# A change to a kernel

A Trainium2 kernel in raw Bass. Each change is traced through the code before it is run; then its result is given, and at the end why.

## The inputs

From the reference program:

~~~python
D_MODEL = 1024
BATCH = 1
SEQ = 512
DEPTH = 2
GRID_W = 64
CTX_LEN = 256
D_MIX = D_MODEL
HEAD_DIM = 64
POOL_GROUPS = 4
POOL_WINDOWS = (2, 4, 8, 16)
POOL_DIM = D_MIX // 4
POOL_GROUP_DIM = POOL_DIM // POOL_GROUPS
NA_HEADS = (D_MIX - POOL_DIM) // 2 // HEAD_DIM
NA_DIM = NA_HEADS * HEAD_DIM
NA_KH = 8
NA_KW = 16
RET_HEADS = (D_MIX - POOL_DIM - NA_DIM) // HEAD_DIM
RET_DIM = RET_HEADS * HEAD_DIM
RET_CHUNK = 128
D_FF = 2816
CONV_W = 3
ROPE_BASE = 10000.0
ROT_QUARTER = HEAD_DIM // 4
EPS = 1e-6
NEG_INF = -1e30
IN_SIZES = (POOL_DIM, NA_DIM, NA_DIM, NA_DIM, RET_DIM, RET_DIM, RET_DIM, RET_DIM)
IN_DIM = sum(IN_SIZES)
SPLIT_POINTS = tuple(int(s) for s in np.cumsum(IN_SIZES)[:-1])
DEPTH_2 = 1
MEM_TOKENS = 256
MLA_HEADS = 8
MLA_NOPE = 64
MLA_ROPE = 32
MLA_V = 64
MLA_Q_RANK = 256
MLA_KV_RANK = 128
Q_BLOCK = 128
HY_WIDTH = D_MODEL - MLA_HEADS * MLA_V
HY_ORDER = 2
HY_DIRS = 2
HY_BANDS = 16
HY_EMB = 1 + 2 * HY_BANDS
HY_FFN = 64
HY_TARGET = 1e-2
OFF_Q = 0
def setup_inputs(seed=0):
    out = dict(first_inputs(seed))
    for name, value in second_inputs(seed + 1).items():
        if name != "x":
            out[name + "_2"] = value
    return out
def setup_inputs(seed=0):
    import zlib
    import numpy as np
    out = dict(_drawn_inputs(seed))
    spreads = {}
    factors = {'norm1_g': 3.088,
     'na_rpb': 8.0,
     'ret_gn_g': 7.065,
     'norm2_g': 2.959,
     'conv_b': 2.903,
     'q_norm_g_2': 3.444,
     'hy_freq_2': 5.769,
     'attn_out_g_2': 3.779,
     'hy_out_g_2': 3.539,
     'cross_norm_g_2': 8.0,
     'mem_norm_g_2': 8.0,
     'ffn_norm_g_2': 2.827,
     'b_route_group_2': 23.953,
     'b_route_expert_2': 14.23,
     'final_norm_g_2': 7.795}
    for name, (base, spread) in spreads.items():
        noise = np.random.default_rng([zlib.crc32(name.encode()), seed]).standard_normal(out[name].shape)
        drawn = base * np.exp(spread * noise) if base else spread * noise
        out[name] = __import__('jax').numpy.asarray(drawn.astype(out[name].dtype))
    for name, factor in factors.items():
        out[name] = (out[name] * factor).astype(out[name].dtype)
    return out
~~~

## The kernel

This version passes the check below. Parts that the changes do not touch are left out, as marked.

~~~python
import contextlib
import dataclasses
import math
import numpy as np
import concourse.bass as bass
from concourse import mybir
from concourse.alu_op_type import AluOpType as ALU
F32 = mybir.dt.float32
F32R = mybir.dt.float32r
ACT = mybir.ActivationFunctionType
AX = mybir.AxisListType.X
P = 128
D = 1024
KT = D // P
S = 512
CTX = 256
T = S + CTX
DEPTH = 2
# ... lines 19 to 21 left out
HEAD = 64
# ... lines 23 to 27 left out
STRIP = 2048
RING = 3
# ... lines 30 to 37 left out
MOD_FIRST = 2 * D // 256
MOD_STRIPS = DEPTH * 6 * D // 256
MOD_CONTEXT, MOD_SECOND = 24, 32
# ... lines 41 to 43 left out
CONVOLVED_AHEAD = 10
POOL, NAQ, NAK, RQ, RK, GATE, NAV, RV, NPX = 0, 2, 5, 8, 11, 14, 17, 20, 23
MIXED = (0, 1, 2, 3, 4, 8, 9, 10)
MQ, MKV, MKR, HY = 0, 2, 3, 4
def strip_plan():
    plan = []
    r = np.arange
    off = np.cumsum([0, 256, 384, 384, 384, 384, 384, 384, 384])
    feature = np.concatenate([r(off[i], off[i + 1]) for i in (0, 1, 2, 4, 5, 7, 3, 6)])
    modulation = [(("w_mod", l), r(D), r(c, c + 256)) for l in range(DEPTH) for c in range(0, 6 * D, 256)]
# ... lines 54 to 60 stand in the diff
            plan.append((("w_up", l), r(D), np.concatenate([r(m * P, m * P + P), D_FF + r(m * P, m * P + P)])))
        for c in range(0, D, P):
            for half in range(2):
                plan.append((("w_down", l), r(half * 1408, half * 1408 + 1408), r(c, c + P)))
    plan.append((("w_in_2", 0), r(D), r(0, 256)))
    plan.append((("w_in_2", 0), r(D), r(256, 416)))
    for c in range(0, 1536, 256):
        plan.append((("w_in_2", 0), r(D), 416 + r(c, c + 256)))
    plan.append((("w_uq_2", 0), r(256), r(768)))
    nope = np.concatenate([h * 128 + r(64) for h in range(MLA_HEADS)])
    plan.append((("w_ukv_2", 0), r(128), np.concatenate([nope, nope + 64])))
# ... lines 72 to 80 left out
WIDTH = [len(rows) // P * len(cols) for _, rows, cols in PLAN]
# ... lines 82 to 85 left out
class Columns:
    def __init__(self):
        self.at, self.n = {}, 0
    def add(self, name, count):
        self.at[name] = self.n
# ... lines 91 to 160 left out
        first = q < 80
# ... lines 162 to 202 left out
def pack_bias(rpb):
    out = np.empty((DEPTH, 3, 4, 2, P, 256), np.float32)
    for i in range(4):
# ... lines 206 to 213 left out
        out[:, :, i] = picked.reshape(DEPTH, 3, 2, P, 256)
    return out.transpose(0, 1, 2, 4, 3, 5).reshape(DEPTH * 12, P, 512)
def lay_out(x):
    x = {k: np.asarray(v) for k, v in x.items()}
    out = dict(constants())
    stream = np.zeros((STRIPS, P, STRIP), np.float32)
    for i, ((name, l), rows, cols) in enumerate(PLAN):
# ... lines 221 to 226 stand in the diff
    experts[:, :, 2 * STRIP:] = x["w_down_2"][0].reshape(EXPERTS, 2, P, D).transpose(0, 2, 1, 3).reshape(EXPERTS, P, STRIP)
    out["experts"] = experts
    out["last_gain"] = np.broadcast_to(x["final_norm_g_2"], (P, D))
# ... lines 230 to 232 left out
    out["tokens"] = np.concatenate([x["x"][0].T.reshape(KT, P, S), x["ctx"][0].T.reshape(KT, P, CTX)], axis=2).transpose(1, 0, 2)
    out["memory"] = x["mem_2"][0].T.reshape(KT, P, 256).transpose(1, 0, 2)
    route = np.concatenate([x["w_route_group_2"][0], x["w_route_expert_2"][0]], axis=1)
    out["route"] = np.zeros((P, KT, 64), np.float32)
    out["route"][:, :, 0:36] = route.reshape(KT, P, 36).transpose(1, 0, 2)
# ... lines 238 to 241 left out
class Signal:
    def __init__(self, nc, name):
        self.sem = nc.alloc_semaphore(name)
        self.base = self.n = 0
    def up(self, by=1):
        self.n += by
        return self.sem
    def at(self, k):
        return self.base + k
# ... lines 251 to 255 left out
def settle(engine, instruction, signal):
    instruction.then_inc(signal.up(), 1)
    engine.wait_ge(signal.sem, signal.now())
class Unit:
    def __init__(self, need, weight, tiles, partitions, width, rows=None, first=0, onto=False, carry=False):
        self.need, self.weight, self.tiles, self.rows, self.onto, self.carry = need, weight, tiles, rows, onto, carry
        self.partitions, self.width, self.first = partitions, width, first
        self.pieces = [(a, b) for a, b in ((first, min(first + width, 512)), (512, first + width)) if a < b]
class Deferred:
    def __init__(self, b, l, which, need_ctx, squares, rstd, rooms):
        self.b, self.l, self.which = b, l, which
        self.first = 0 if need_ctx else CTX
        self.width = T if need_ctx else S
        self.squares, self.rstd = tiles_in(self.width, squares)[0:4], rstd[:, 0:self.width]
        self.rooms = rooms
        self.segments = [(0, S, CTX - self.first, 0)] + ([(S, T, 0, 1)] if need_ctx else [])
        self.area, self.offset = b.ps[:, 3072:4096], self.first
        shift = 0 if which == 0 else 3 * KT
        self.shift = lambda k: b.mods[:, l, :, shift + k]
    def high(self, act, k):
        room = self.rooms[k][1]
        for a, z, to, s in self.segments:
            act.activation(self.b.rounded(room[:, to:to + z - a]), self.b.h[:, k, a:z], ACT.Identity,
                           scale=self.b.gains[:, self.l, s, self.which, k:k + 1])
# ... lines 280 to 282 left out
        for a, z, to, s in self.segments:
# ... lines 284 to 287 left out
    def square(self, act, k):
        squared, added = self.b.sig("squared"), self.b.sig("squares_added")
# ... lines 290 to 292 left out
        act.activation(dst, self.b.h[:, k, 0:self.width], ACT.Square).then_inc(squared.up(), 1)
    def add_squares(self, dve):
        squared, added = self.b.sig("squared"), self.b.sig("squares_added")
        total = self.squares[0]
        for k in range(1, KT):
            dve.wait_ge(squared.sem, squared.at(k + 1))
# ... lines 299 to 306 left out
    def on_scalar(self, act):
        for k in range(KT):
            self.square(act, k)
        self.root(act, self.area)
    def on_vector(self, dve):
        self.add_squares(dve)
        self.invert(dve)
# ... lines 314 to 319 left out
    def root(self, act, area):
        summed, rooted = self.b.sig("summed"), self.b.sig("rooted")
        act.wait_ge(summed.sem, summed.at(1))
        act.activation(self.rstd, area[:, 0:self.width], ACT.Sqrt, scale=1.0 / D, bias=EPS).then_inc(rooted.up(), 1)
    def invert(self, dve):
        rooted, vstep = self.b.sig("rooted"), self.b.sig("vector_step")
# ... lines 326 to 341 left out
class FilterFeatures:
    def __init__(self, b):
        self.b = b
        self.h = tiles_in(S, b.big[:, 16384:17408])
        b.features = self.h[1]
        self.steps = b.h[0:64, 0:2, S:T]
        self.done, self.ready, self.sined = b.sig("features_done"), b.sig("reduced"), b.sig("sined")
    def on_tensor(self, pe, i):
        b = self.b
        if i == 2:
            pe.wait_ge(b.hyena_landed, 64)
            pe.matmul(b.bank(1)[0:64, :], b.v("w1", 0, 64)[0:33, :], b.work[0:33, 10240:10240 + S], start=True, stop=True).then_inc(self.done.up(), 1)
        if i == 5:
            pe.wait_ge(self.sined.sem, self.sined.at(1))
            pe.matmul(b.bank(3)[0:64, :], b.v("w2", 0, 64)[0:64, :], self.h[0][0:64, :], start=True, stop=True).then_inc(self.done.up(), 1)
    def on_vector(self, dve, i):
        b, vstep = self.b, self.b.sig("vector_step")
        if i == 0:
            dve.memset(self.h[1][64:65, :], 1.0)
        if i in (2, 5):
            n = i // 5
            value = self.h[n][0:64, :]
            dve.wait_ge(self.done.sem, self.done.at(n + 1))
            settle(dve, dve.tensor_scalar(value, b.bank(1 + 2 * n)[0:64, :], b.v("hy_f", n)[0:64, :], b.v("hy_f", 2 + n)[0:64, :], ALU.add, ALU.mult), vstep)
            b.sine(dve, value.rearrange("p (a c) -> p a c", a=2), self.steps, vstep).then_inc(self.ready.up(), 1)
    def on_scalar(self, act, i):
        b = self.b
        if i == 2:
            act.wait_ge(b.hyena_landed, 64)
            decay = b.work[:, 8192:10240]
            act.activation(decay, decay, ACT.Abs)
        if i in (3, 6):
            n = i // 6
            act.wait_ge(self.ready.sem, self.ready.at(n + 1))
            act.activation(self.h[n][0:64, :], self.h[n][0:64, :], ACT.Sin).then_inc(self.sined.up(), 1)
class PairNorm:
    offset = 0
    def __init__(self, b, rooms, totals, passing, rstd, first_rstd):
        self.b, self.rooms, self.totals, self.passing, self.rstd, self.first_rstd = b, rooms, totals, passing, rstd, first_rstd
        self.areas = [b.bank(6), b.bank(7)]
# ... lines 382 to 389 left out
    def on_scalar(self, act):
        b = self.b
        squared, added, varied, rooted = b.sig("squared"), b.sig("squares_added"), b.sig("varied"), b.sig("rooted")
        for n in range(2 * KT):
            k, which = divmod(n, 2)
            if n >= 4:
                act.wait_ge(added.sem, added.at(n - 3))
            dst = self.totals[which] if k == 0 else self.passing[which]
            act.activation(dst, b.x[:, k, :], ACT.Square, scale=b.v("final_g", k) if which else 1.0).then_inc(squared.up(), 1)
        for which, root in ((1, self.rstd), (0, self.first_rstd)):
            act.wait_ge(varied.sem, varied.at(2))
            act.activation(root, root, ACT.Sqrt).then_inc(rooted.up(), 1)
# ... lines 402 to 410 left out
    def on_vector(self, dve):
        b = self.b
        squared, added, varied, rooted, vstep = b.sig("squared"), b.sig("squares_added"), b.sig("varied"), b.sig("rooted"), b.sig("vector_step")
        for n in range(2, 2 * KT):
            k, which = divmod(n, 2)
            dve.wait_ge(squared.sem, squared.at(n + 1))
            if n >= 4:
                dve.wait_ge(added.sem, added.at(n - 3))
            total = self.totals[which]
            dve.tensor_tensor(total, total, self.passing[which], ALU.add).then_inc(added.up(), 1)
        dve.wait_ge(b.sig("summed").sem, b.sig("summed").at(1))
        settle(dve, dve.tensor_scalar(self.first_rstd, self.areas[0], 1.0 / D, EPS, ALU.mult, ALU.add), varied)
        settle(dve, dve.tensor_scalar(self.rstd, self.first_rstd, EPS, None, ALU.mult), vstep)
        settle(dve, dve.scalar_tensor_tensor(out=self.rstd, in0=self.areas[1], scalar=1.0 / D, in1=self.rstd, op0=ALU.mult, op1=ALU.add), varied)
        dve.wait_ge(rooted.sem, rooted.at(1))
        settle(dve, dve.reciprocal(self.rstd, self.rstd), vstep)
# ... lines 427 to 430 left out
class OutputNorm:
    offset = 0
    def __init__(self, b, rooms, root):
        self.b, self.rooms, self.root = b, rooms, root
# ... lines 435 to 447 left out
    def on_scalar(self, act):
        pass
    def on_vector(self, dve):
        pass
    def before(self, pe, i):
        pass
class MemoryNorm:
    offset = 0
    def __init__(self, b, rooms, memory, squares, rstd, token_rstd):
        self.b, self.rooms, self.memory, self.squares, self.rstd, self.token_rstd = b, rooms, memory, squares, rstd, token_rstd
        self.areas = [b.bank(7, 256), b.bank(6)]
        self.token_area = b.bank(7)[:, 256:258]
# ... lines 460 to 464 left out
        return act.activation(self.b.rounded(self.rooms[k][1]), value, ACT.Identity, scale=gain)
# ... lines 466 to 480 left out
    def on_scalar(self, act):
        b = self.b
        act.wait_ge(b.sig("summed").sem, b.sig("summed").at(1))
        for root, area in ((self.rstd[0], self.areas[0]), (self.token_rstd, self.token_area), (self.rstd[1], self.areas[1])):
            act.activation(root, area, ACT.Sqrt, scale=1.0 / D, bias=EPS).then_inc(b.sig("rooted").up(), 1)
    def on_vector(self, dve):
        b = self.b
        for n, root in enumerate((self.rstd[0], self.token_rstd)):
            dve.wait_ge(b.sig("rooted").sem, b.sig("rooted").at(n + 1))
            settle(dve, dve.reciprocal(root, root), b.sig("vector_step"))
# ... lines 491 to 501 left out
class ModulationProducts:
    def __init__(self, b, first, count, bank, partial, resident=None):
        self.b, self.first, self.count, self.partial, self.resident = b, first, count, partial, resident
        assert count <= 16
        self.partial_ps = bank[:, 0:256]
        self.sums_ps = b.bank(2, 256) if resident else bank[:, 256:512]
        self.copied, self.summed = b.sig("partial_copied"), b.sig("partial_summed")
    def products(self, pe, n):
        b = self.b
        if self.resident:
            strip, landed = self.resident[n]
            pe.wait_ge(landed, 16)
        else:
            strip = b.strip(pe, len(b.freed_at))
        at = 2 * n
# ... lines 517 to 526 left out
    def copy(self, act):
        act.wait_ge(self.b.done.sem, self.end)
        act.activation(self.partial, self.partial_ps, ACT.Copy).then_inc(self.copied.up(), 1)
# ... lines 530 to 534 left out
    def finish(self, dve):
        b, vstep = self.b, self.b.sig("vector_step")
        dve.wait_ge(self.summed.sem, self.summed.at(1))
        ps = self.sums_ps[:, 0:64].rearrange("p (t n s) -> p n t s", t=2, s=2)
        pairs = lambda a: a.rearrange("p (n t) -> p n t", t=2)
        for l in range(DEPTH):
            a = max(2 * self.first, l * 48)
            z = min(2 * (self.first + self.count), (l + 1) * 48)
            for s in range(2):
                if a < z:
                    settle(dve, dve.tensor_tensor(pairs(b.mods[:, l, s, a - l * 48:z - l * 48]), ps[:, a // 2 - self.first:z // 2 - self.first, :, s],
                                                  pairs(b.v(("b_mod", l), a - l * 48, z - a)), ALU.add), vstep)
                for which, name, m in ((0, "norm1_g", 1), (1, "norm2_g", 4)):
# ... lines 548 to 553 stand in the diff
        self.signals = {}
        self.twins = {}
        def alloc(name, cols, twin=False):
            at = (nc.sbuf_base + 31) // 32 * 32
            area = nc.alloc_sbuf_tensor(name, [P, cols], F32)[:, :]
# ... lines 559 to 562 left out
        self.h = alloc("h", KT * T).rearrange("p (k t) -> p k t", k=KT)
        self.xn = alloc("xn", KT * (T + 2), twin=True)
        self.big = alloc("big", 17664, twin=True)
# ... lines 566 to 569 left out
        self.mods = alloc("mods", DEPTH * 2 * 48).rearrange("p (l s m) -> p l s m", l=DEPTH, s=2)
        self.gains = alloc("gains", DEPTH * 2 * 2 * KT).rearrange("p (l s n k) -> p l s n k", l=DEPTH, s=2, n=2)
        self.small = alloc("small", 128)
        self.work = alloc("work", 10872, twin=True)
        self.ps = nc.alloc_psum_tensor("ps", [P, 4096], F32)[:, :]
        self.ident = self.base[:, 0:P]
        self.ones = self.base[:, P:2 * P]
# ... lines 577 to 585 left out
        self.cond = self.work[:, 10376:10872].rearrange("p (k s) -> p k s", k=KT)
        self.cond_kept = self.small[:, 104:120].rearrange("p (k s) -> p k s", k=KT)
# ... lines 588 to 593 left out
        self.landed = [nc.alloc_semaphore(f"strip_landed_{i}") for i in range(RING)]
        self.done = self.sig("product_done")
        self.joined = None
    def sig(self, name):
        if name not in self.signals:
            self.signals[name] = Signal(self.nc, name)
        return self.signals[name]
# ... lines 601 to 615 left out
    def v(self, name, i=0, n=1):
        a = VEC[name] + i
        return self.vec[:, a:a + n]
    def bank(self, b, width=512, rows=P, first=0):
        return self.ps[first:first + rows, b * 512:b * 512 + width]
# ... lines 621 to 627 stand in the diff
                sp.wait_ge(self.done.sem, self.freed_at[i - RING])
# ... lines 629 to 634 stand in the diff
        a = (i % RING) * STRIP
        return self.ring[:, a:a + WIDTH[i]]
    def rounded(self, area):
        return self.twins[area.tensor.name][:, area.offset:area.offset + area.shape[1]]
# ... lines 639 to 642 left out
    def split_ahead(self, count, first=None):
        views = []
        first = len(self.freed_at) if first is None else first
# ... lines 646 to 650 left out
    def high_ahead(self, act, views):
        strip_high = self.sig("strip_high")
        for n, value, high in views:
            self.split_high(act, self.strip(act, n), high).then_inc(strip_high.up(), 1)
# ... lines 655 to 667 left out
    def strips_freed(self, count):
        self.freed_at += [self.done.now()] * count
    def load(self, items):
        landed = self.sig("inputs_landed")
        with self.stage() as block:
            @block.scalar
            def _(act):
                for dst, src in items:
                    act.dma_start(dst, src).then_inc(landed.up(16), 16)
                act.wait_ge(landed.sem, landed.now())
# ... lines 678 to 684 stand in the diff
        strip_high, strip_low = self.sig("strip_high"), self.sig("strip_low")
        slots = 8 // banks_each
        ahead, self.ahead = self.ahead, 0
        last_unit = {s: i for i, u in enumerate(units) for s in u.need}
# ... lines 689 to 691 left out
        total = strips + following_strip
        offset = deferred.offset if deferred else 0
# ... lines 694 to 720 left out
        with self.stage() as block:
            @block.tensor
            def _(pe):
                seen_strips, seen_tiles = 0, 0
                self.keep_multiplying(pe, self.bank(7), waiting[0])
                for i, u in enumerate(units):
# ... lines 727 to 734 left out
                    for j, tile in enumerate(u.tiles):
# ... lines 736 to 742 left out
                        if tile >= seen_tiles:
                            seen_tiles = tile + 1
                            if seen_tiles > tiles_ahead:
                                pe.wait_ge(tile_low.sem, tile_low.at(seen_tiles - tiles_ahead))
# ... lines 747 to 757 left out
                if waiting[1]:
                    oldest = len(units) - slots
                    pe.wait_ge(taken.sem, taken.at(evicted[oldest]))
                    self.keep_multiplying(pe, self.bank(oldest % slots * banks_each), waiting[1])
            @block.sync
# ... lines 763 to 769 stand in the diff
                block.gpsimd(gpsimd)
            @block.vector
            def _(dve):
                def take(i):
                    if not units[i].carry:
                        dve.wait_ge(done.sem, ends[i])
                        finish(dve, i, place(i)).then_inc(taken.up(), 1)
                    if after:
                        after(dve, i)
                    if beside:
# ... lines 780 to 789 left out
                def split_tile(k):
# ... lines 791 to 793 left out
                    (deferred.low(dve, k) if deferred else self.split_low(dve, *sources[k])).then_inc(tile_low.up(), 1)
                split_order(split_strip, split_tile, lambda: deferred.on_vector(dve), take)
            @block.scalar
            def _(act):
                def split_strip(s):
                    if s >= 2:
                        act.wait_ge(done.sem, self.freed_at[first + s - 2])
                    strip = self.strip(act, first + s)
# ... lines 802 to 807 left out
                def split_tile(k):
                    if release:
                        release(act, k)
                    (deferred.high(act, k) if deferred else self.split_high(act, *sources[k])).then_inc(tile_high.up(), 1)
# ... lines 812 to 820 left out
    def attention(self, heads, nq, width, depth, q, k, v, outs, scale, tmp, modulation=None, prefetch=None, ahead=0, normed_pairs=None, paired=None,
# ... lines 822 to 826 left out
        vstep = self.sig("vector_step")
        n_out = len(outs(0))
        units = heads * nq
# ... lines 830 to 839 left out
        squared, summed = self.sig("squared"), self.sig("summed")
# ... lines 841 to 853 left out
        with self.stage() as block:
            @block.tensor
            def _(pe):
                def sum_pair(p):
                    pe.wait_ge(squared.sem, squared.at(p + 1))
                    pe.matmul(self.bank(5), self.ones, normed_pairs.areas[p % 2], start=p == 0, stop=p == heads // 2 - 1).then_inc(summed.up(), 1)
# ... lines 860 to 921 left out
            def _(dve):
                def top(u):
# ... lines 924 to 926 left out
                    dve.tensor_scalar(stat[:, 1, b:b + 1], stat[:, 0, b:b + 1], -scale, None, ALU.mult).then_inc(tk.up(), 1)
# ... lines 928 to 961 left out
            def _(act):
# ... lines 963 to 969 left out
                def copy(u):
                    act.wait_ge(turned.sem, turned.at(u + 1))
                    if u >= 4:
                        act.wait_ge(valued.sem, valued.at((u - 4) // group + 1))
                    act.activation(pt[u % 4], tpsum[u % len(tpsum)].rearrange("p (k q) -> p k q", k=nk), ACT.Copy).then_inc(copied.up(), 1)
                def square_pair(p):
# ... lines 976 to 978 left out
                    act.activation(normed_pairs.areas[p % 2], normed_pairs.tiles(p), ACT.Square).then_inc(squared.up(), 1)
                for u in range(3):
                    exponentials(u)
                for u in range(units):
# ... lines 983 to 987 left out
                    if u in piece_at:
                        n, value, high = strip_pieces[piece_at[u]]
                        act.wait_ge(self.landed[n % RING], 16 * (n // RING + 1))
# ... lines 991 to 1002 left out
    def start(self):
        landed, done = self.sig("inputs_landed"), self.sig("conditioned")
        zeroed = self.sig("zeroed")
        self.first_modulation = [(self.big[:, i * STRIP:(i + 1) * STRIP], self.nc.alloc_semaphore(f"first_modulation_landed_{i}")) for i in range(MOD_FIRST)]
        with self.stage() as block:
# ... lines 1008 to 1016 left out
            def _(act):
                for dst, src in ((self.vec, self.t["vectors"]), (self.base, self.t["base"])):
                    act.dma_start(dst, src).then_inc(landed.up(16), 16)
                act.wait_ge(landed.sem, landed.now())
                act.wait_ge(zeroed.sem, zeroed.at(1))
                act.activation(self.cond_kept, self.v("c", 0, 16).rearrange("p (k s) -> p k s", s=2), ACT.Silu)
                act.activation(self.cond[:, :, 30:32], self.v("c", 0, 16).rearrange("p (k s) -> p k s", s=2), ACT.Silu).then_inc(done.up(), 1)
                act.wait_ge(done.sem, done.now())
            @block.vector
            def _(dve):
                dve.memset(self.cond, 0.0).then_inc(zeroed.up(), 1)
    def modulation(self):
        work = ModulationProducts(self, 0, MOD_FIRST, self.bank(0), self.work[:, 0:256], self.first_modulation)
# ... lines 1030 to 1046 left out
    def input_projection(self, l, need_ctx):
        px = self.big[:, 0:NPX * T].rearrange("p (n t) -> p n t", n=NPX)
        self.px = px
        w = self.work
        rooms = list(zip(tiles_in(T + 2, w[:, 0:KT * (T + 2)]), tiles_in(T + 2, self.xn)))
        deferred = Deferred(self, l, 0, True, w[:, 6160:9232], w[:, 9232:10000], rooms)
        whole = [need_ctx or NAK <= m < RQ or RK <= m < GATE or NAV <= m for m in range(NPX)]
        units = [Unit([m // 2], halves(m), range(KT), P, T + 2 if whole[m] else S + 2, first=0 if whole[m] else CTX) for m in range(NPX)]
        bias = self.small[:, 0:2 * NPX].rearrange("p (m s) -> p m s", s=2)
        def finish(dve, m, ps):
# ... lines 1057 to 1075 left out
        def pool_windows(pool):
            pool.wait_ge(self.sig("summed").sem, self.sig("summed").at(1))
            pool.wait_ge(self.edges_landed, 16)
            for n in range(2):
# ... lines 1080 to 1086 stand in the diff
    def windows(self, pool, n, areas, need_ctx):
        px, step = self.px, self.sig("pool_step")
        padded, sums = areas[0], areas[1:]
        runs = [(0, S, EDGE), (S, T, EDGE + S + EDGE)] if need_ctx else [(0, S, EDGE)]
        width = runs[-1][2] + runs[-1][1] - runs[-1][0] + EDGE
        settle(pool, pool.memset(padded[:, 0:width], 0.0), step)
        for a, b, o in runs:
            settle(pool, pool.tensor_copy(padded[:, o:o + b - a], px[:, n, a:b]), step)
        lo, hi = 1, width
        settle(pool, pool.tensor_tensor(sums[0][:, 1:width], padded[:, 0:width - 1], padded[:, 1:width], ALU.add), step)
        for level in range(2 + 2 * n):
            dst = sums[level % 2]
            if level > 0:
                src, half = sums[(level + 1) % 2], 2 ** (level - 1)
# ... lines 1101 to 1111 left out
    def neighbourhood(self, l, need_ctx):
        px = self.px
# ... lines 1114 to 1119 left out
        centring, centred = self.xn[:, 5760:5888], self.sig("centred")
        values_turned, values_copied, table_landed = self.sig("values_turned"), self.sig("values_copied"), self.sig("table_landed")
        turning = [self.bank(2 + n, 384) for n in range(4)]
        exchange = self.xn[:, 5888:6016]
# ... lines 1124 to 1132 stand in the diff
        vstep, zeroed = self.sig("vector_step"), self.sig("zeroed")
        units, ahead = 12, 4
        bias_in = [self.sig(f"bias_landed_{i}") for i in range(ahead)]
        pbuf = [a.rearrange("p (e k) -> p e k", e=2) for a in tiles_in(1024, w[:, 0:3072], self.high[0][:, 0:1024])]
# ... lines 1137 to 1141 left out
        half = [slice(0, 64), slice(64, 128)]
# ... lines 1143 to 1148 left out
        with self.stage() as block:
            @block.tensor
            def _(pe):
# ... lines 1152 to 1180 left out
                def turn_values(n):
                    tile, a = value_tiles[n]
                    if n in (0, 9):
                        pe.wait_ge(shifted.sem, shifted.at(tile + 3 - NPX))
# ... lines 1185 to 1188 left out
                    for p in range(3):
                        part = turning[n % 4][:, p * P:(p + 1) * P]
# ... lines 1191 to 1195 left out
                def exchange_rows(i):
                    n = 15 + i
                    pe.wait_ge(values_copied.sem, values_copied.at(n - 3))
                    pe.matmul(self.bank(2 + n % 4), exchange, px[:, RQ + i, 0:S], start=True, stop=True).then_inc(values_turned.up(), 1)
# ... lines 1200 to 1206 left out
                pe.wait_ge(shifted.sem, shifted.at(GATE - NPX))
# ... lines 1208 to 1214 left out
                pe.wait_ge(centred.sem, centred.at(1))
                for n in range(9, 15):
                    turn_values(n)
# ... lines 1218 to 1225 stand in the diff
                    if u >= units - 2:
                        mix_pool(u - units + 2)
                    for n in share[u][0:2]:
                        modulation.products(pe, n)
                    turn(u)
                    for n in share[u][2:]:
                        modulation.products(pe, n)
                    if u >= 1:
                        values(u - 1)
                if modulation:
# ... lines 1236 to 1257 left out
            def _(dve):
# ... lines 1259 to 1276 left out
                def rotate(step):
                    i, part = divmod(step, 3)
# ... lines 1279 to 1281 left out
                    elif part == 1:
# ... lines 1283 to 1286 left out
                dve.wait_ge(zeroed.sem, zeroed.at(0))
                for u in range(2):
                    top(u)
                swapped = lambda a: a.rearrange("p (b e c) -> p b e c", e=2, c=16)
# ... lines 1291 to 1299 stand in the diff
                    for ready in range(2 if u == 0 else u + 3, min(u + 4, units)):
                        top(ready)
                    if u == 2:
                        dve.wait_ge(table_landed.sem, table_landed.at(16))
# ... lines 1304 to 1318 left out
            def _(act):
# ... lines 1320 to 1332 left out
                def copy_values(n):
# ... lines 1334 to 1336 left out
                    else:
                        act.activation(px[:, NAV + n - 15, 0:S], self.bank(2 + n % 4), ACT.Copy).then_inc(values_copied.up(), 1)
                for u in range(3):
                    for n in range((0, 5, 9)[u], (5, 9, 21)[u]):
                        copy_values(n)
                    exponentials(u)
                for u in range(units):
# ... lines 1344 to 1350 stand in the diff
        def rows(h):
            return slice(64 * (h % 2), 64 * (h % 2) + 64)
        def arrive(pe, area, n):
            if area == "scores" and n < 2:
# ... lines 1355 to 1363 left out
        self.attention(
# ... lines 1365 to 1369 left out
            scale=HEAD ** -0.5, tmp=self.work, prefetch=self.load_ramp,
            modulation=ModulationProducts(self, MOD_CONTEXT, MOD_SECOND - MOD_CONTEXT, self.bank(5), self.work[:, 9216:9472]),
# ... lines 1372 to 1374 left out
    def retention(self, l, need_ctx):
        px, vr = self.px, self.vr
        w = self.work
        at = [0]
# ... lines 1379 to 1389 left out
        at[0] = 1560
# ... lines 1391 to 1399 left out
        landed, vstep = self.sig("inputs_landed"), self.sig("vector_step")
# ... lines 1401 to 1403 left out
        weighed, valued, stored = self.sig("weighed"), self.sig("valued"), self.sig("stored")
        squared, varied, logged, rooted, gated = self.sig("squared"), self.sig("varied"), self.sig("logged"), self.sig("rooted"), self.sig("gated")
# ... lines 1406 to 1417 left out
        with self.stage() as block:
            @block.tensor
            def _(pe):
# ... lines 1421 to 1440 left out
                def scores(p):
                    if p == 0:
                        pe.wait_ge(decayed.sem, decayed.at(12))
                    else:
                        pe.wait_ge(weighed.sem, weighed.at(2 * p))
# ... lines 1446 to 1452 left out
                def values(p):
                    pe.wait_ge(weighed.sem, weighed.at(2 * (p + 1)))
# ... lines 1455 to 1477 left out
                def variances(p):
                    pe.wait_ge(squared.sem, squared.at(p + 1))
                    if p == 1:
                        pe.wait_ge(logged.sem, logged.at(1))
                    else:
                        pe.wait_ge(weighed.sem, weighed.at(6))
# ... lines 1484 to 1626 left out
    def output_projection(self, src, segments, residual, prefetch=None, add=None, gpsimd=None, next_sources=None, tiles_ahead=0, rooms=None, after=None, waiting=(1, 2)):
        width = segments[-1][1]
        units = [Unit([m // 2], halves(m), range(KT), P, width) for m in range(KT)]
# ... lines 1630 to 1637 left out
        def finish(eng, i, ps):
# ... lines 1639 to 1645 left out
        self.project(units, 4, finish, banks_each=2, prefetch=prefetch, add=add, gpsimd=gpsimd, after=after,
                     following_strip=bool(next_sources), following_halves=bool(next_sources), tiles_ahead=tiles_ahead, waiting=waiting,
                     sources=[(src(k)[:, 0:width], room) for k, room in zip(range(KT), rooms or tiles_in(width, self.work))])
# ... lines 1649 to 1655 left out
        rooms = list(zip(lows, tiles_in(width + 2, self.xn)))[0:KT]
        return Deferred(self, l, 1, need_ctx, self.work[:, 3088:6176], self.big[:, FT * width:FT * width + width], rooms)
    def ffn_up(self, l, need_ctx, deferred):
# ... lines 1659 to 1671 left out
        silued, zeroed, vstep, gated = self.sig("silued"), self.sig("zeroed"), self.sig("vector_step"), self.sig("gated")
        tile_low = self.sig("tile_low")
# ... lines 1674 to 1677 left out
        first = len(self.freed_at)
# ... lines 1679 to 1715 left out
        with self.stage() as block:
# ... lines 1717 to 1755 left out
            def _(act):
# ... lines 1757 to 1773 left out
                for i, c in halves_of:
# ... lines 1775 to 1791 left out
                    if (i, c) == (last, 0):
# ... lines 1793 to 1795 left out
                        part = strip_parts[0] if need_ctx else slice(0, WIDTH[number])
# ... lines 1797 to 1801 left out
            def _(dve):
# ... lines 1803 to 1806 left out
                def evict(i, c):
                    ps = products[i % 2][c]
# ... lines 1809 to 1870 left out
        units = [Unit([2 * m, 2 * m + 1], lambda w, j: w[j // 11].rearrange("p (k c) -> p k c", k=FT // 2)[:, j % 11, :], range(FT), P, width)
                 for m in range(KT)]
# ... lines 1873 to 1878 left out
        sources, tiles_ahead = self.down_sources(l, width)
# ... lines 1880 to 1902 left out
        def loads(sp):
            sp.wait_ge(left.done, left.all_done)
            sp.wait_ge(left.last_gated, left.last_all_gated)
            self.load_hyena_inputs(sp)
# ... lines 1907 to 1932 left out
        settle(eng, eng.scalar_tensor_tensor(out=arg, in0=k, scalar=-two_pi_hi, in1=arg, op0=ALU.mult, op1=ALU.add), vstep)
        settle(eng, eng.scalar_tensor_tensor(out=arg, in0=k, scalar=-two_pi_lo, in1=arg, op0=ALU.mult, op1=ALU.add), vstep)
# ... lines 1935 to 1938 left out
        for dst, src in ((w[:, 10240:10240 + S + 5], self.t["hyena"]), (w[0:65, 6144:8192], self.t["filter"]), (w[:, 8192:10240], self.t["decay"]),
                         (w[:, 0:6144], self.t["dft"])):
# ... lines 1941 to 1951 left out
        done, vstep = self.sig("product_done"), self.sig("vector_step")
# ... lines 1953 to 1955 left out
        units = [(o, t, d) for o in range(2) for t in range(4) for d in range(2)]
# ... lines 1957 to 2047 left out
        units = []
# ... lines 2049 to 2055 left out
        rooms = [self.xn[:, a:a + S] for a in (4096, 5120, 5632)]
# ... lines 2057 to 2071 left out
        self.project(units, 8, finish, sources=norm.rooms, deferred=norm, tiles_ahead=PAIRED_AHEAD, add=add, after=after, waiting=(0, 1),
                     add_from=HY)
    def convolve_centre(self, act, i, out):
        src, weight, bias = self.p2[:, HY + i, :], self.v("hy_cw", 12 + i), self.v("hy_cb", i)
# ... lines 2076 to 2078 left out
        src, before, after = self.p2[:, HY + i, :], self.v("hy_cw", i), self.v("hy_cw", 24 + i)
        dve.scalar_tensor_tensor(out=c[:, 1:256], in0=src[:, 0:255], scalar=before, in1=c[:, 1:256], op0=ALU.mult, op1=ALU.add)
        settle(dve, dve.scalar_tensor_tensor(out=c[:, 256:512], in0=src[:, 255:511][:, ::-1], scalar=before, in1=c[:, 256:512],
                                             op0=ALU.mult, op1=ALU.add), self.sig("vector_step"))
# ... lines 2083 to 2087 left out
        rooms = [(w[:, 6144 + k * S:6144 + (k + 1) * S], xn[:, k, :]) for k in range(KT)]
# ... lines 2089 to 2098 left out
        done, vstep, conv, turned = self.sig("product_done"), self.sig("vector_step"), self.sig("convolved"), self.sig("turned")
        copied, centre, skip_in = self.sig("copied"), self.sig("centred"), self.sig("inputs_landed")
        squared, summed = self.sig("squared"), self.sig("summed")
# ... lines 2102 to 2232 left out
        squared, rooted, normed = self.sig("squared"), self.sig("rooted"), self.sig("normalised")
# ... lines 2234 to 2281 left out
        first, self.ahead = len(self.freed_at), 0
# ... lines 2283 to 2287 left out
        units = [(kind, h) for h in range(MLA_HEADS) for kind in "qk"] + [("v", t) for t in range(4)]
# ... lines 2289 to 2378 left out
    def load_memory(self, sp):
        self.memory, self.memory_landed = self.bigs(0, KT, 256), self.nc.alloc_semaphore("memory_landed")
# ... lines 2381 to 2384 left out
        units = [Unit([m // 4], half_strip(m), range(4), P, S, carry=True) for m in range(KT)]
        units += [Unit([2 + m // 4], half_strip(m), range(4, 8), P, S, onto=True) for m in range(KT)]
        rooms = list(zip([mix[:, k, :] for k in (4, 5, 6, 7, 0, 1, 2, 3)], self.hyena_high() + tiles_in(S, w[:, 0:4 * S])))
# ... lines 2388 to 2390 left out
        squared, added = self.sig("squared"), self.sig("squares_added")
# ... lines 2392 to 2752 left out
    def __init__(self, b):
        self.b = b
        self.rows = b.big[:, 8192:16384].rearrange("p (e t c) -> p e t c", e=2, t=4)
        self.y = b.xn[:, 0:4 * D].rearrange("p (t c) -> p t c", t=4)
        self.squares = [b.big[:, i * D:(i + 1) * D] for i in range(2)]
        self.total, self.root = b.small[:, 0:4], b.small[:, 4:8]
        self.paired, self.spread, self.summed, self.squared = b.sig("rows_added"), b.sig("valued"), b.sig("summed"), b.sig("squared")
        self.rooted, self.inverted, self.normalised, self.out_stored = b.sig("rooted"), b.sig("vector_step"), b.sig("normalised"), b.sig("outputs_stored")
# ... lines 2761 to 2806 left out
class DenseExperts:
    turns = EXPERTS // 2
    def __init__(self, b):
        self.b, nc = b, b.nc
        self.xn = b.xns(KT, S)
        big = b.big
        self.gu = [big[:, e * 6144:e * 6144 + 4096].rearrange("p (k c) -> p k c", k=KT) for e in range(2)]
        self.dn = [big[:, e * 6144 + 4096:(e + 1) * 6144].rearrange("p (k c) -> p k c", k=2) for e in range(2)]
        self.comb = [big[:, 12288 + i * S:12288 + (i + 1) * S] for i in range(2)]
        self.act_t = [big[:, 13312 + i * S:13312 + (i + 1) * S] for i in range(2)]
        self.hidden = [b.work[:, i * S:(i + 1) * S] for i in range(4)]
        self.gu_landed = [nc.alloc_semaphore(f"dense_gate_up_landed_{i}") for i in range(2)]
        self.dn_landed = [nc.alloc_semaphore(f"dense_down_landed_{i}") for i in range(2)]
        self.comb_landed = [nc.alloc_semaphore(f"combine_landed_{i}") for i in range(2)]
        self.cleared = b.sig("zeroed")
        self.rstd, self.comb_t = b.work[:, 2048:2560], b.work[:, 2560:3072]
        (self.summed, self.rooted, self.inverted, self.normed, self.comb_turned, self.comb_copied, self.comb_stored) = (
            nc.alloc_semaphore("dense_" + n) for n in ("summed", "rooted", "inverted", "normed", "combine_turned", "combine_copied", "combine_stored"))
        sparse = b.sparse
        self.up_done, self.silued, self.hidden_done, self.down_done = sparse.up_done, sparse.silued, sparse.hidden_done, sparse.down_done
        self.added, self.weighed = nc.alloc_semaphore("dense_added"), nc.alloc_semaphore("dense_silu_weighed")
# ... lines 2828 to 2935 left out
class SparseExperts:
    pairs = EXPERTS // 2
    def __init__(self, b):
# ... lines 2939 to 2950 left out
        self.gu_landed = [nc.alloc_semaphore(f"gate_up_landed_{i}") for i in range(6)]
        self.gu_rest_landed = [nc.alloc_semaphore(f"gate_up_rest_landed_{i}") for i in range(6)]
# ... lines 2953 to 2955 left out
        self.stored = [nc.alloc_semaphore(f"rows_stored_{i}") for i in range(2)]
# ... lines 2957 to 3114 left out
~~~

## The check

Each version is built for the chip and then run in the instruction-level simulator with its race detector on. The run must end, and the outputs must be finite and agree with the reference within bounds. A version can fail by a data race, a semaphore race, a deadlock, NaN or inf, wrong values, a read of memory that it has not written, or a refusal by the build. The simulator fills memory that was never written with NaN and refuses most reads of bytes that still belong to an earlier tile.

## Change 1, to the kernel above

~~~diff
--- before.py
+++ after.py
@@ -54,7 +54,7 @@
     for l in range(DEPTH):
         for c in range(0, NPX * P, 256):
             plan.append((("w_in", l), r(D), feature[c:c + 256]))
-        plan += modulation[MOD_FIRST:MOD_SECOND] if l == 0 else modulation[MOD_SECOND:]
+        plan += modulation[MOD_FIRST:MOD_SECOND] if l == 0 else []
         for c in range(0, D, 256):
             plan.append((("w_out", l), r(D), r(c, c + 256)))
         for m in range(FT):
@@ -221,6 +221,8 @@
         stream[i, :, :WIDTH[i]] = pack_strip(x[name][l], rows, cols)
     out["stream"] = stream
     out["first_modulation"] = np.stack([pack_strip(x["w_mod"][0], np.arange(D), np.arange(c, c + 256)) for c in range(0, 256 * MOD_FIRST, 256)])
+    late = x["w_mod"][1][:, MOD_SECOND * 256 - 6 * D:].reshape(2, 4, P, 8, 512)
+    out["late_modulation"] = late.transpose(3, 0, 2, 1, 4).reshape(2 * 8, P, STRIP)
     experts = np.empty((EXPERTS, P, 3 * STRIP), np.float32)
     both = np.concatenate([x[name][0].reshape(EXPERTS, KT, P, 256) for name in ("w_gate_2", "w_up_2")], axis=3)
     experts[:, :, :2 * STRIP] = both.transpose(0, 2, 1, 3).reshape(EXPERTS, P, 2 * STRIP)
@@ -548,6 +550,63 @@
                     if a <= l * 48 + m * KT < z:
                         dve.scalar_tensor_tensor(out=b.gains[:, l, s, which, :], in0=b.mods[:, l, s, m * KT:(m + 1) * KT],
                                                  scalar=1.0, in1=b.v((name, l), 0, KT), op0=ALU.add, op1=ALU.mult)
+class LateModulation:
+    first_unit, count = 2, 16
+    def __init__(self, b):
+        self.b, px = b, b.big[:, 0:NPX * T].rearrange("p (n t) -> p n t", n=NPX)
+        spare = lambda rows: px[:, rows, S:T]
+        self.rooms = [[spare(slice(0, 5)), spare(slice(8, 11))], [b.h[:, :, S:T]]]
+        self.tiles = [[spare(slice(0, 2)), spare(slice(2, 4)), spare(slice(4, 9, 4)), spare(slice(9, 11))],
+                      [b.h[:, 2 * j:2 * j + 2, S:T] for j in range(4)]]
+        self.totals = [b.work[:, 10000:10512].rearrange("p (a c) -> p a c", a=2), spare(slice(14, 16))]
+        self.sums_ps = b.ps[:, 4032:4064]
+        self.landed = [b.sig(f"bias_landed_{2 + i}") for i in range(2)]
+        self.weighed, self.totalled = b.sig("partial_copied"), b.sig("partial_summed")
+    def load(self, sp, q):
+        if q >= 2:
+            sp.wait_ge(self.weighed.sem, self.weighed.at(q - 1))
+        src = self.b.t["late_modulation"][q].rearrange("p (a c) -> p a c", c=256)
+        at = 0
+        for room in self.rooms[q % 2]:
+            n = room.shape[1]
+            sp.dma_start(room, src[:, at:at + n, :]).then_inc(self.landed[q % 2].up(16), 16)
+            at += n
+    def on_tensor(self, pe, i):
+        d = (i - self.first_unit - 3) // 2
+        if (i - self.first_unit) % 2 == 1 and 0 <= d < self.count // 2:
+            pe.wait_ge(self.weighed.sem, self.weighed.at(2 * d + 2))
+            for t in range(4):
+                mm = pe.matmul(self.sums_ps[:, 4 * d + t:4 * d + t + 1], self.totals[d % 2][:, t // 2, t % 2 * P:(t % 2 + 1) * P], self.b.ones[:, 0:1],
+                               start=True, stop=True)
+            mm.then_inc(self.totalled.up(), 1)
+    def on_vector(self, dve, i):
+        b, q = self.b, i - self.first_unit
+        vstep = b.sig("vector_step")
+        if 0 <= q < self.count:
+            d, part = divmod(q, 2)
+            total = self.totals[d % 2]
+            dve.wait_ge(self.landed[part].sem, self.landed[part].at(16 * (d + 1) * len(self.rooms[part])))
+            if part == 0 and d >= 2:
+                dve.wait_ge(self.totalled.sem, self.totalled.at(d - 1))
+            for j, tile in enumerate(self.tiles[part]):
+                scale = b.cond_kept[:, 4 * part + j, 0:1]
+                if (part, j) == (0, 0):
+                    ins = dve.tensor_scalar(total, tile, scale, None, ALU.mult)
+                else:
+                    ins = dve.scalar_tensor_tensor(out=total, in0=tile, scalar=scale, in1=total, op0=ALU.mult, op1=ALU.add)
+                if j < 3:
+                    settle(dve, ins, vstep)
+                else:
+                    settle(dve, ins, self.weighed)
+        if q == self.count + 1:
+            dve.wait_ge(self.totalled.sem, self.totalled.at(self.count // 2))
+            a = 2 * MOD_SECOND - 48
+            dve.memset(b.mods[:, 1, 1, a:48], 0.0)
+            settle(dve, dve.tensor_tensor(b.mods[:, 1, 0, a:48], self.sums_ps, b.v(("b_mod", 1), a, 48 - a), ALU.add), vstep)
+            dve.scalar_tensor_tensor(out=b.gains[:, 1, 0, 1, :], in0=b.mods[:, 1, 0, 4 * KT:5 * KT], scalar=1.0, in1=b.v(("norm2_g", 1), 0, KT),
+                                     op0=ALU.add, op1=ALU.mult)
+    def on_scalar(self, act, i):
+        pass
 class Builder:
     def __init__(self, nc, t, out):
         self.nc, self.t, self.out = nc, t, out
@@ -621,7 +680,7 @@
     def keep_multiplying(self, pe, area, count):
         for _ in range(count):
             pe.matmul(area, self.ones, self.base[:, 0:area.shape[1]], start=True, stop=True)
-    def load_strips(self, sp, most=RING):
+    def load_strips(self, sp, most=RING, between=None):
         until = min(len(self.freed_at) + most, STRIPS)
         for i in range(self.issued, until):
             if i >= RING:
@@ -629,6 +688,8 @@
             slot = i % RING
             sp.dma_start(self.ring[:, slot * STRIP:slot * STRIP + WIDTH[i]],
                          self.t["stream"][i, :, 0:WIDTH[i]]).then_inc(self.landed[slot], 16)
+            if between:
+                between(i)
         self.issued = until
     def strip(self, pe, i):
         pe.wait_ge(self.landed[i % RING], 16 * (i // RING + 1))
@@ -678,7 +739,7 @@
         done, taken = self.done, self.sig("taken_by_vector")
     def project(self, units, strips, finish, sources, banks_each=1, prefetch=None, deferred=None, add=None, gpsimd=None,
                 early=None, following_strip=False, loads=None, following_halves=False, after=None, beside=None, tiles_ahead=0, waiting=(0, 0),
-                add_from=0, late=range(0), arrive=None, release=None):
+                add_from=0, late=range(0), arrive=None, release=None, between=None):
         first = len(self.freed_at)
         done, taken = self.done, self.sig("taken_by_vector")
         tile_high, tile_low = self.sig("tile_high"), self.sig("tile_low")
@@ -763,7 +824,7 @@
             def _(sp):
                 if loads:
                     loads(sp)
-                self.load_strips(sp)
+                self.load_strips(sp, between=(lambda i: between(sp, i - first)) if between else None)
                 if prefetch:
                     prefetch(sp)
             if gpsimd:
@@ -1080,7 +1141,18 @@
                 pool.wait_ge(shifted.sem, shifted.at(n + 1))
                 self.windows(pool, n, tiles_in(EDGE + S + EDGE + CTX + EDGE, w[:, 6160:6160 + 3 * 792]), need_ctx)
             pool.memset(self.bias_rooms[:, 2:4, :, 256:512], 0.0).then_inc(zeroed.up(), 1)
-        self.project(units, 12, finish, banks_each=2, sources=rooms, deferred=deferred, add=add, gpsimd=pool_windows, waiting=(2 if l else 0, 0))
+        late, squared = LateModulation(self) if l else None, self.sig("squared")
+        def loads(sp):
+            late.load(sp, 0)
+            sp.wait_ge(squared.sem, squared.at(KT))
+            sp.wait_ge(self.sig("tile_low").sem, self.sig("tile_low").at(KT))
+            late.load(sp, 1)
+        def between(sp, strip):
+            for q in (2 * strip - 4, 2 * strip - 3):
+                if 2 <= q < late.count:
+                    late.load(sp, q)
+        self.project(units, 12, finish, banks_each=2, sources=rooms, deferred=deferred, add=add, gpsimd=pool_windows, waiting=(2 if l else 0, 0),
+                     loads=loads if l else None, between=between if l else None, beside=late)
     def load_bias(self, queue, l, u):
         landed = self.sig(f"bias_landed_{u % 4}")
         queue.dma_start(self.bias_rooms[:, (u + 2) % 4, :, 0:256], self.t["bias"][12 * l + u].rearrange("p (e k) -> p e k", e=2)).then_inc(landed.up(16), 16)
@@ -1124,9 +1196,7 @@
         pool_runs = [(0, S), (S, T)] if need_ctx else [(0, S)]
         pool_evicted = self.sig("pool_evicted")
         pool_mixed, pooled = self.sig("pool_mixed"), [self.ps[:, 3072:4096], self.ps[:, 0:1024]]
-        first, end = (MOD_FIRST, MOD_CONTEXT) if l == 0 else (MOD_SECOND, MOD_STRIPS)
-        modulation = ModulationProducts(self, first, end - first, self.bank(5), w[:, 9216:9472])
-        conditioned = self.sig("conditioned")
+        modulation = ModulationProducts(self, MOD_FIRST, MOD_CONTEXT - MOD_FIRST, self.bank(5), w[:, 9216:9472]) if l == 0 else None
         scored, tk = self.sig("scored"), self.sig("max_taken")
         exped, inverted, normed = self.sig("exponentials"), self.sig("sums_inverted"), self.sig("normalised")
         turned, copied, valued, stored = self.sig("turned"), self.sig("turned_copied"), self.sig("valued"), self.sig("stored")
@@ -1218,8 +1288,6 @@
                 for i in range(6):
                     exchange_rows(i)
                 pe.wait_ge(values_copied.sem, values_copied.at(21))
-                if l > 0:
-                    pe.wait_ge(conditioned.sem, conditioned.at(1))
                 for u in range(units):
                     if u + 3 < units:
                         scores(u + 3)
@@ -1291,9 +1359,6 @@
                 for e in range(2):
                     dve.tensor_copy(swapped(exchange)[:, :, e, :], swapped(self.ident)[:, :, 1 - e, :])
                 dve.tensor_tensor(centring, self.ident, self.group, ALU.subtract).then_inc(centred.up(), 1)
-                if l > 0:
-                    settle(dve, dve.memset(self.cond, 0.0), vstep)
-                    dve.tensor_copy(self.cond[:, :, 30:32], self.cond_kept).then_inc(conditioned.up(), 1)
                 dve.wait_ge(zeroed.sem, zeroed.at(1))
                 for u in range(units):
                     invert(u)
@@ -1344,7 +1409,8 @@
                     copies(u)
                     if u + 3 < units:
                         exponentials(u + 3)
-                modulation.copy(act)
+                if modulation:
+                    modulation.copy(act)
     def context_attention(self):
         px, va = self.px, self.va
         copied, pool_evicted, stored, stepped = self.sig("turned_copied"), self.sig("pool_evicted"), self.sig("stored"), self.sig("vector_step")
~~~

### Trace

**Step 1. The diff in order.**
- `strip_plan`: layer 1 loses `modulation[MOD_SECOND:]`, so strips and ring phases after it move.
- `lay_out`: adds the DRAM input `late_modulation`, 16 × P × 2048.
- `LateModulation`: rooms in `px` and `h` columns S:T, totals in `work[10000:10512]` and `px` rows 14:16, sums in PSUM 4032:4064 (bank 7), signals `bias_landed_2/3`, `partial_copied`, `partial_summed`.
- `load_strips` and `project`: a `between` hook on the sync queue.
- `input_projection`: `loads`, `between` and `beside` for l=1.
- `neighbourhood`: `modulation` is None for l=1; the `cond` refresh and `conditioned` waits go.
- Scalar block: `if modulation:` guards the copy.

**Step 2. Does the packed weight match the arithmetic?** MOD_FIRST is 8, MOD_SECOND 32, MOD_STRIPS 48. `32*256 - 6144` is 2048, so 4096 columns remain. `reshape(2, 4, P, 8, 512)` makes a row part·512 + j·128 + p and a column d·512 + c. The transpose gives q = 2d + part, with j·512 + c in the free dimension. `load` views this as 8 rows of 256, so tile j is rows 2j and 2j+1. Room 0 puts rows 0–4 in px 0–4 and rows 5–7 in px 8–10. Tile 2 is rows 4 and 5, that is px 4 and 8, which `slice(4, 9, 4)` names; tile 3 is px 9 and 10. The scalar `cond_kept[:, 4 * part + j, 0:1]` matches row block k. The indexing agrees.

**Step 3. Are the sums and outputs right?** Each matmul has lhsT [P,128] and rhs `ones[:, 0:1]`, so it gives [128,1]; column 4d+t is feature block 16+4d+t. Thirty-two columns fill `mods[:, 1, 0, 16:48]`, since a = 64 − 48 = 16. `norm2_g` uses m = 4 as the old `finish` did. For s=1 the shifts become zeros. Layer 1 has no context FFN, and blocks 0–15 of layer 1 come from strips 24–31 in `context_attention`. The `norm2_g` part of `gains` for s=0 is written only after the settle on `mods`.

**Step 4. Are the spare bytes free?** `whole` is false at l=1 for rows 0–4, 8–10 and 14–16; these units are S+2 wide. `windows` uses the run (0, S). `work` is taken to 6160 by rooms, to 9232 by squares, to 10000 by `rstd`, so totals begin at the next column. They overlap `cond` at 10376, whose layer 1 users are exactly the removed ones. The `finish` body is left out; the narrow units are what says it leaves S:T alone.

**Step 5. May load 1 overwrite context h while the norm reads it?** `square` and `high` read h on ScalarE, `low` on VectorE. `loads` waits `squared.at(KT)` and `tile_low.at(KT)` before `late.load(sp, 1)`. Each squared increment rides on its activation, and `tile_low` rides on each low part, which follows its high part. `summed` precedes normalisation. No unit rereads these columns of `h`, so the order holds.

**Step 6. Landing counts.** Part 0 makes two DMAs, 32 per load, and waits 32(d+1); part 1 waits 16(d+1). Load q waits `weighed.at(q - 1)`, the end of consumer q−2, so there is never another load of that slot in flight; the shared-semaphore hazard that the Trainium skill describes for overlapping DMAs does not arise. `at` counts from `base`; the code that moves `base` is left out, but other stages reuse names such as `squared` the same way.

**Step 7. Can sync stall the ring?** If three strips are already issued, sync runs strips 3–14. Strip 3 waits for strip 0; then load 2 waits weighed 1 (unit 2) and load 3 weighed 2 (unit 3). Strip 4 serves units 8 and 9. Middle: strip 6 is followed by loads 8 and 9, needing units 8 and 9. Last: strip 9 is followed by loads 14 and 15, needing units 14 and 15, and consumed at 16 and 17. Strip s needs VectorE only through unit 2s−5 and is used at 2s. A cycle would need the split of strip s queued before `take(2s-5)`, while that split reuses a room freed by unit 2s−3. `split_order` is left out; no cycle is shown. Had `issued` lagged, loads would still begin at strip 3.

**Step 8. The VectorE/TensorE handshake.** For d=0, units 2 and 3 bring weighed to 2; `on_tensor(5)` waits 2 and raises totalled to 1. For d=2, unit 6 waits totalled 1 before refilling total 0. For d=7, unit 17 raises weighed to 16, `on_tensor(19)` waits 16, and VectorE at 19 waits totalled 8. There are 23 units, so 19 is reached. Every chained vector operation is settled, which the skill requires for a same-engine read after write.

**Step 9. Bank 7.** Four slots of two banks put units 3, 7, 11, 15 and 19 in banks 6 and 7, at columns to 3842; the sums lie above. `start=True` clears a bank's bits, not data, by the skill's PSUM rules, so whole units issued before or after lose nothing. Do the small matmuls meet an eviction? `on_tensor(i)` waits for vector work at unit i−2. At 5 and 9, `take(3)` and `take(7)` are over. At 7, 11, 15, 19 the answer depends on placement: if called before unit i's products, TensorE order and the `done` wait protect `take(i)`; if after, `take(7)` could be unordered with these writes in one bank. The call is among left-out lines. The last read, at unit 19, waits totalled 8, and no unit 23 follows.

**Step 10. `neighbourhood` with None.** The removed waits guarded only `cond`. The tensor block already holds `if modulation:`, and the scalar copy gains it. `share` and the vector finish are in left-out lines; `share[u]` must be empty at l=1. The pre-existing guard suggests None was provided for, but this cannot be confirmed.

**Step 11. Weighing.** No printed line shows a fault. The riskiest new access is the write of bank 7 beside slot 3's eviction; `pe.wait_ge(self.weighed.sem, self.weighed.at(2 * d + 2))` closes it for earlier units, with the call's place remaining open. Next come the hidden uses of `modulation`. The forecast is a pass, with a bank race as the leading alternative.

Verdict before the run: it passes the check (chance of passing: 68 in 100).

### Result

The version passed the check. It also gave the right result on a Trainium2 chip.

## Why change 1 passed

A near version read memory that it had not written, or went out of bounds:

~~~text
RuntimeError: Attempt to read data for sbuf tensor mods (id: 15) accessed memory that's partially uninitialized
~~~

From that version to this one:

~~~diff
--- before.py
+++ after.py
@@ -602,4 +602,5 @@
             dve.wait_ge(self.totalled.sem, self.totalled.at(self.count // 2))
             a = 2 * MOD_SECOND - 48
+            dve.memset(b.mods[:, 1, 1, a:48], 0.0)
             settle(dve, dve.tensor_tensor(b.mods[:, 1, 0, a:48], self.sums_ps, b.v(("b_mod", 1), a, 48 - a), ALU.add), vstep)
             dve.scalar_tensor_tensor(out=b.gains[:, 1, 0, 1, :], in0=b.mods[:, 1, 0, 4 * KT:5 * KT], scalar=1.0, in1=b.v(("norm2_g", 1), 0, KT),
~~~

The place where the near version broke is the context half of layer 1's modulation. In the kernel before the change, `finish` of `ModulationProducts` ran `for s in range(2)` and wrote `b.mods[:, l, s, a - l * 48:z - l * 48]` for both halves. `LateModulation` computes only s=0 and writes `b.mods[:, 1, 0, a:48]`, with a = 2·32 − 48 = 16.

A later reader can still take both halves: `Deferred` has `self.shift = lambda k: b.mods[:, l, :, shift + k]`, and for `which` 1 the shift is 3·8 = 24, so it names columns 24 to 31 of s=0 and s=1. The line `dve.memset(b.mods[:, 1, 1, a:48], 0.0)` gives the s=1 bytes a value.

The near version differs only by lacking that memset, and its message says a read of `mods` was "partially uninitialized", which fits s=0 written and s=1 not. The message does not name the reader; the `shift` operand is the likely one. The deciding rule comes from the check and the message: a read such as this one of `mods` may not touch unwritten bytes, even in a column whose result may not matter. How the reader uses the s=1 column is in left-out lines. The near version on a chip: not run.

The trace in hindsight. Step 3 came closest: it saw "For s=1 the shifts become zeros" but did not ask who reads both halves, so the memset's necessity went unstated. Step 11 instead ranked bank 7 as the riskiest access; the near version's run shows the `mods` read as a demonstrated risk. The packing, landing counts, ring distances and handshake values recount correctly.

Step 7 rested on the unseen `split_order`, step 9 on the unseen place of the `on_tensor` call, step 10 on the unseen `share` and vector `finish`, and step 3's absence of a layer 1 context FFN on calls not printed. The pass settles these for the simulator: no deadlock, no bank 7 race and no failing use of a None `modulation`. On the chip, the right result was reported.

To carry over. When a change replaces a producer that filled every half of a buffer with one that fills only the half needed, look for later operands that span both halves, such as a `:` index, and find the line that writes the other half before that read.
